# A change to a kernel

A Trainium2 kernel in raw Bass. Each change is traced through the code before it is run; then its result is given, and at the end why.

## The inputs

From the reference program:

~~~python
D_MODEL = 1024
BATCH = 1
SEQ = 256
DEPTH = 2
HEAD_DIM = 64
EPS = 1e-6
DA_HEADS = 4
DA_QK = HEAD_DIM
DA_V = 2 * HEAD_DIM
DA_WIDTH = DA_HEADS * DA_V
Q_BLOCK = 128
ROPE_THETA = 500000.0
ROT_DIM = HEAD_DIM // 4
SC_WIDTH = 256
SC_GROUPS = 4
CONV_W = 3
GLA_HEADS = 4
GLA_DK = 32
GLA_DV = 64
GLA_KW = GLA_HEADS * GLA_DK
GLA_VW = GLA_HEADS * GLA_DV
GLA_GATE_RANK = 16
GLA_GATE_TEMP = 16.0
GLA_CHUNK = 64
MIX_WIDTH = DA_WIDTH + SC_WIDTH + GLA_VW
IN_SIZES = (DA_HEADS * 2 * DA_QK, DA_HEADS * 2 * DA_QK, DA_WIDTH,
            SC_WIDTH, SC_WIDTH, SC_WIDTH,
            GLA_KW, GLA_KW, GLA_VW, GLA_VW, GLA_GATE_RANK)
IN_WIDTH = 3088
PEER_HEADS = 8
PEER_NKEYS = 128
PEER_EXPERTS = PEER_NKEYS * PEER_NKEYS
PEER_HALF = 128
PEER_QDIM = 2 * PEER_HALF
PEER_TOPK = 16
PEER_TOKEN_BLOCK = 128
GRID_W = 64
CTX_LEN = 256
N_MOD = 6
NORM_EPS = 1e-6
LN_EPS = 1e-5
A_WIDTH = 3 * D_MODEL // 4
A_HEAD_DIM = 64
A_HEADS = A_WIDTH // A_HEAD_DIM
A_RANK_W = 64
A_RANK_A = 64
def setup_inputs(seed=0):
    out = dict(first_inputs(seed))
    for name, value in second_inputs(seed + 1).items():
        if name != "x":
            out[name + "_2"] = value
    return out
def setup_inputs(seed=0):
    import zlib
    import numpy as np
    out = dict(_drawn_inputs(seed))
    spreads = {}
    factors = {'diff_norm': 2.687,
     'gla_norm': 3.771,
     'norm_ffn': 3.918,
     'l0_norm1_2': 4.778,
     'l0_w2_2': 7.631,
     'l0_a0_2': 4.387,
     'l0_lnx_g_2': 29.627,
     'l0_lnx_b_2': 29.146,
     'l0_norm2_2': 12.306,
     'l1_mod_b_2': 3.251,
     'l1_norm1_2': 8.0,
     'l1_q_norm_2': 8.0,
     'l1_k_norm_2': 8.0,
     'l1_dw_b_2': 64.0,
     'l1_cn_g_2': 64.0,
     'l1_cn_b_2': 64.0,
     'l1_norm2_2': 35.703,
     'norm_f_2': 7.949}
    for name, (base, spread) in spreads.items():
        noise = np.random.default_rng([zlib.crc32(name.encode()), seed]).standard_normal(out[name].shape)
        drawn = base * np.exp(spread * noise) if base else spread * noise
        out[name] = jnp.asarray(drawn.astype(out[name].dtype))
    for name, factor in factors.items():
        out[name] = (out[name] * factor).astype(out[name].dtype)
    return out
~~~

## The kernel

This version passes the check below. Parts that the changes do not touch are left out, as marked.

~~~python
from contextlib import ExitStack, contextmanager
from itertools import chain
import numpy as np
import concourse.bass as bass
from concourse import mybir
F32 = mybir.dt.float32
U32 = mybir.dt.uint32
I32 = mybir.dt.int32
ALU = mybir.AluOpType
ACT = mybir.ActivationFunctionType
AX_X = mybir.AxisListType.X
P = 128
# ... lines 13 to 21 left out
PK_H, PK_KEYS, PK_TOP = 8, 128, 16
# ... lines 23 to 30 left out
CH = 32
# ... lines 32 to 45 left out
    row, col = p[:, None] % CH, np.arange(CH)[None, :]
# ... lines 47 to 66 left out
    same = p[:, None] // 64 == p[None, :] // 64
# ... lines 68 to 78 left out
def stage(nc, *signals):
# ... lines 80 to 89 left out
def linker(engine, sem):
    count = [0]
# ... lines 92 to 96 left out
def view(ap, *dims, off=0):
    return bass.AP(ap.tensor, ap.offset + off, [list(ap.ap[0])] + [list(d) for d in dims])
# ... lines 99 to 102 left out
        self.ps = ps
# ... lines 104 to 113 left out
        self.chunk_of = tiles["chunk_of"]
# ... lines 115 to 121 left out
    tiles = {name: ctx.enter_context(nc.sbuf_tensor(f"c_{name}", [P, consts[name].shape[1]], F32)) for name in names}
    with stage(nc, "consts_in") as (block, consts_in):
        @block.sync
        def _(sp):
            for name in names:
                sp.dma_start(tiles[name][:], consts[name]).then_inc(consts_in, 16)
            sp.wait_ge(consts_in, 16 * len(names))
    return tiles
def setup(nc, ctx, consts):
    tiles = load_consts(nc, ctx, consts, [name for name in consts if name not in MIXER_CONSTS])
    banks = [ctx.enter_context(nc.psum_tensor(f"bank{i}", [P, 512], F32)) for i in range(8)]
    return Core(banks, tiles)
def norm_stage(nc, c, X, T, gain, H, HT, mods=(), early=()):
    per = T // max(len(mods), 1)
    with ExitStack() as s:
# ... lines 137 to 139 left out
        st = s.enter_context(nc.sbuf_tensor(f"st{_n[0]}", [P, 4, T], F32))
# ... lines 141 to 208 left out
def linear_stage(nc, c, W, n_chunks, width, lhs, T, put, rows=P, gate=None, first=None):
# ... lines 210 to 212 left out
    with ExitStack() as s:
        wb = [first if b == 0 and first is not None else s.enter_context(nc.sbuf_tensor(f"wb{_n[0]}_{b}", [P, kt, width], F32))
              for b in range(nb)]
        tmp = s.enter_context(nc.sbuf_tensor(f"gated{_n[0]}", [P, width], F32)) if gate else None
        with stage(nc, "w_in0", "w_in1", "w_free0", "w_free1", "sums0", "sums1", "banks_free0", "banks_free1", "dve_step",
# ... lines 218 to 223 left out
            def _(sp):
                load_all(sp, load, w_in, pairs, n_chunks, first)
# ... lines 226 to 247 left out
            def _(dve):
                dve.sem_inc(banks_free[0], 1)
                dve.sem_inc(banks_free[1], 1)
                def store(i, b):
                    for t in range(T):
                        dve.wait_ge(sums[b], i * T + t + 1)
                        src = c.ps[b * 4 + t][0:rows, 0:width]
                        if gate:
# ... lines 256 to 259 left out
                            src = tmp[:]
# ... lines 261 to 270 left out
def linear_t_stage(nc, c, W, n_chunks, blocks, HT, tokens, put, first=None):
# ... lines 272 to 284 left out
            def _(sp):
                load_all(sp, load, w_in, pairs, n_chunks, first)
# ... lines 287 to 329 left out
        def _(pe):
            for n, (src, dst) in enumerate(jobs):
                k = src.shape[0]
                pe.transpose(slot(n, dst.shape[0]), src, c.ident[0:k, 0:k]).then_inc(turned, 1)
        @block.scalar
        def _(act):
            for n, (src, dst) in enumerate(jobs):
                if (n // 4) % 2 == 0:
                    act.wait_ge(turned, min(n - n % 4 + 4, len(jobs)))
                    act.copy(dst, slot(n, dst.shape[0])).then_inc(act_stored, 1)
        @block.vector
        def _(dve):
            for n, (src, dst) in enumerate(jobs):
                if (n // 4) % 2 == 1:
                    dve.wait_ge(turned, min(n - n % 4 + 4, len(jobs)))
                    dve.tensor_copy(dst, slot(n, dst.shape[0])).then_inc(dve_stored, 1)
PK_CHUNK = 4
PARTS = ((0, 0, 2), (0, 2, 4), (0, 4, 8), (1, 0, 4), (1, 4, 8))
# ... lines 348 to 356 left out
        self.at = 0
# ... lines 358 to 370 left out
    for _ in range(n):
        next(steps, None)
def peer(nc, c, X, H, w_q, room, per_head, u, v, base, gate_row=None):
# ... lines 374 to 377 left out
    with ExitStack() as s:
# ... lines 379 to 388 left out
        row = room.part(SLOTS)
# ... lines 390 to 404 left out
        with stage(nc, "keys_turned", "keys_out", "projected", "queries_out", "scored", "scores_out", "step", "shifted",
# ... lines 406 to 411 left out
            def _(sp):
                for n in range(1, CHUNKS):
                    sp.dma_start(w_q_chunk(ring, n), W[:, :, n * PK_CHUNK * P:(n + 1) * PK_CHUNK * P]).then_inc(w_in[n], 16)
# ... lines 415 to 436 left out
            def _(pe):
# ... lines 438 to 453 left out
                def score(p):
                    t, first, last = PARTS[p]
# ... lines 456 to 475 left out
            def _(act):
                def queries(*heads):
                    for h in heads:
                        act.wait_ge(projected, h + 1)
                        act.copy(QT[:, 2 * h:2 * h + 2, :].rearrange("p a b -> p (a b)"), c.ps[h % 4][:]).then_inc(queries_out, 1)
                def scores(p):
                    t, first, last = PARTS[p]
# ... lines 483 to 488 left out
                def exps(p):
                    t, first, last = PARTS[p]
                    act.wait_ge(shifted, p + 1)
                    act.activation(shift[:, t, first:last], shift[:, t, first:last], ACT.Exp).then_inc(exped, 1)
# ... lines 493 to 509 left out
            def _(dve):
# ... lines 511 to 537 left out
                def search(p):
                    t, first, last = PARTS[p]
                    nh = last - first
                    hs, rows = slice(first, last), slice(2 * first, 2 * last)
                    slots, off = slice(first * PK_TOP, last * PK_TOP), first * 2 * PK_TOP
# ... lines 543 to 589 left out
                def dot(t, n):
                    m = t * SLOTS + n
                    dve.wait_ge(landed[m % RING], 16 * (m // RING + 1))
                    dve.tensor_tensor_reduce(out=ring[:, m % RING, :], in0=ring[:, m % RING, :], in1=H[:, t, :],
                                             scale=1.0, scalar=0.0, op0=ALU.mult, op1=ALU.add,
# ... lines 595 to 611 left out
                def sums(t):
                    for n in range(SLOTS):
                        m = (T + t) * SLOTS + n
                        to = acc[:, n % 2, :]
# ... lines 616 to 667 left out
            def _(sp):
                sp.dma_start(pos[:], positions).then_inc(pos_in, 16)
# ... lines 670 to 688 left out
            def _(act):
                act.wait_ge(reduced, 1)
                act.activation(ROPE[:], ang[:], ACT.Sin)
# ... lines 692 to 708 left out
        def _(act):
            act.wait_ge(mean_sq, 1)
            act.activation(st[:, 2 * n:3 * n], st[:, n:2 * n], ACT.Sqrt).then_inc(root, 1)
def first_block(nc, c, I, X, scratch, consts):
    T = 2
    with ExitStack() as fb:
# ... lines 715 to 720 left out
        with nc.Fori(0, 2) as L:
            def row(name):
                return I[name][bass.ds(L, 1)].rearrange("a d -> (a d)")
            with ExitStack() as mx:
# ... lines 725 to 732 left out
                with ExitStack() as s:
                    first = s.enter_context(nc.sbuf_tensor("w_in_first", [P, KT, IN1 // 8], F32))
# ... lines 735 to 755 left out
def differential_attention(nc, c, I, L, LC, ROPE, PR, O, MT):
    with ExitStack() as s:
# ... lines 758 to 765 left out
        SM = sb("SM", [P, 2, 2, 2 * P])
# ... lines 767 to 775 left out
            def _(sp):
                for n, name in enumerate(("lam_q1", "lam_k1", "lam_q2", "lam_k2")):
                    sp.dma_start(LV[:, n, :], bcast_row(I[name][bass.ds(L, 1)].rearrange("a d -> (a d)"), P)).then_inc(vec_in, 16)
                sp.dma_start(gain[:], bcast_row(I["diff_norm"][bass.ds(L, 1)].rearrange("a d -> (a d)"), P)).then_inc(vec_in, 16)
                sp.wait_ge(vec_in, 80)
            @block.scalar
            def _(act):
                act.wait_ge(dotted, 2)
                act.activation(lst[:, 2:4], lst[:, 0:2], ACT.Exp).then_inc(exped, 1)
# ... lines 785 to 807 left out
        with nc.Fori(0, DA_HEADS) as h:
            with stage(nc, "q_staged", "scored", "dve_step", "shifted", "exped", "a_ready", "a_turned", "at_stored", "summed") as (
# ... lines 810 to 851 left out
                def _(act):
# ... lines 853 to 857 left out
                    for b in range(2):
                        act.wait_ge(a_turned, 2 * b + 2)
                        act.copy(AT[:, b], c.ps[2 + b][:, 0:2 * P].rearrange("p (a b) -> p a b", a=2)).then_inc(at_stored, 1)
# ... lines 861 to 882 left out
def gla(nc, c, I, L, PR, OG, MT, scratch, early):
    E = GLA_DV
    S_ = 2 * P
    with ExitStack() as s:
# ... lines 887 to 904 left out
        PARTS = 8
        EP = E // PARTS
        with stage(nc, "w_in", "v_out", "gated", "neg_ready", "act_step", "soft_ready", "dve_step", "alpha_ready", "kv_ready",
# ... lines 908 to 928 left out
            def _(pool):
                for n in range(1, PARTS):
                    outer(pool, n).then_inc(kv_ready, 1)
            @block.tensor
            def _(pe):
                pe.wait_ge(w_in, 48)
                pe.matmul(c.ps[0][:, 0:S_], w2[:], LT[:], start=True, stop=True).then_inc(gated, 1)
                for n in range(PARTS):
                    pe.wait_ge(q_done, n + 1)
# ... lines 938 to 944 left out
            def _(dve):
# ... lines 946 to 954 left out
                for n in range(PARTS):
# ... lines 956 to 960 left out
                    dve.scalar_tensor_tensor(part(n), part(n), GLA_DK ** -0.5, view(GQ[:], [0, EP], [1, S_]),
                                             ALU.mult, ALU.mult).then_inc(q_done, 1)
# ... lines 963 to 966 left out
            def _(act):
# ... lines 968 to 972 left out
                act.activation(al[:, 0, :], al[:, 3, :], ACT.Exp, scale=-1.0 / 16.0).then_inc(alpha_ready, 1)
# ... lines 974 to 976 left out
            def _(sp):
                sp.dma_start(*early).then_inc(early_in, 16)
                sp.wait_ge(early_in, 16)
            @block.scalar
            def _(act):
                act.activation(sq[:].rearrange("p (t n) -> p t n", t=2), PR[:, :, COL_GR:COL_GR + 4 * E], ACT.Sigmoid).then_inc(sig, 1)
            @block.vector
            def _(dve):
                link = linker(dve, dve_step)
                dve.wait_ge(sig, 1)
                s3 = sq[:].rearrange("p (t n) -> p t n", t=2)
                link(dve.tensor_tensor(s3, s3, PR[:, :, COL_GR:COL_GR + 4 * E], ALU.mult))
                link(dve.tensor_tensor(OGb[:], OGb[:], s3, ALU.mult))
# ... lines 990 to 1003 left out
            def _(sp):
                sp.dma_start(cond[0:8, :], I["c_ctx"].rearrange("(k p) -> k p", p=P)).then_inc(cond_in, 16)
                sp.dma_start(cond[8:16, :], I["c"].rearrange("b (k p) -> (b k) p", p=P)).then_inc(cond_in, 16)
                sp.dma_start(out[:], bcast_row(bias, 2)).then_inc(bias_in, 16)
                sp.wait_ge(bias_in, 16)
            @block.scalar
            def _(act):
                act.wait_ge(cond_in, 32)
                act.activation(sil[:], cond[:], ACT.Sigmoid).then_inc(sig, 1)
            @block.vector
            def _(dve):
                dve.wait_ge(sig, 1)
                dve.tensor_tensor(sil[:], sil[:], cond[:], ALU.mult).then_inc(silu_done, 1)
# ... lines 1017 to 1022 left out
            def _(sp):
                sp.dma_start(rows_out, out[:]).then_inc(rows_stored, 16)
                sp.wait_ge(rows_stored, 16)
# ... lines 1026 to 1056 left out
                def _(sp):
                    for q in range(nq):
                        sp.dma_start(GR[:, q, :], bcast_row(mod_row(q + layer, 2), P)).then_inc(gate_in, 16)
                    sp.wait_ge(gate_in, 16 * nq)
# ... lines 1061 to 1077 left out
def rwkv_fourier(nc, c, w, HT, Z, CP, W_first, first_scope):
    S_ = 4 * P
    NB = A_BLK
    with ExitStack() as s:
# ... lines 1082 to 1084 left out
        with ExitStack() as s2:
            rows = s2.enter_context(nc.sbuf_tensor("rw_rows", [96, P], F32))
            at = {}
            with stage(nc, "rows_in") as (block, rows_in):
                @block.sync
                def _(sp):
                    r = 0
                    for name, n in (("shift_prev", 21), ("shift_next", 21), ("w0", 12), ("a0", 12), ("k_k", 6), ("k_a", 6),
                                    ("r_k", 6), ("lnx_g", 6), ("lnx_b", 6)):
                        src = w(name)
                        if len(src.shape) == 2:
                            src = src.rearrange("a b -> (a b)")
                        sp.dma_start(rows[r:r + n, :], src.rearrange("(n p) -> n p", p=P)).then_inc(rows_in, 16)
# ... lines 1098 to 1115 left out
                def _(dve):
                    link = linker(dve, dve_step)
                    link(dve.tensor_tensor(SHC[:], CP[:, 0:21], CP[:, 21:42], ALU.add))
                    link(dve.tensor_scalar(SHC[:], SHC[:], -1.0, 1.0, ALU.mult, ALU.add))
# ... lines 1120 to 1137 left out
                    def _(act):
                        for n in range(3):
                            act.wait_ge(shifted, n + 1)
                            act.copy(Z[:, bass.ds(g * 3 + n, 1), :].rearrange("p a b -> p (a b)"),
                                     t1[:, n].rearrange("p q t -> p (q t)"))
# ... lines 1143 to 1153 left out
                def _(sp):
                    sp.dma_start(W2[:], w("w2").rearrange("d r n -> (d r) n")).then_inc(w2_in, 16)
                    sp.dma_start(A2[:], w("a2").rearrange("d r n -> (d r) n")).then_inc(w2_in, 16)
                    sp.wait_ge(w2_in, 32)
# ... lines 1158 to 1172 left out
                def _(pe):
                    for b in range(NB):
                        pe.wait_ge(squared, b + 1)
                        pe.matmul(c.ps[b][:], c.ones64[:], sq[:, b, :], start=True, stop=True).then_inc(summed, 1)
                @block.scalar
                def _(act):
                    act.activation(Z[:, 18, :], Z[:, 18, :], ACT.Tanh)
                    act.activation(Z[:, 20, :], Z[:, 20, :], ACT.Sigmoid)
                    for b in range(NB):
                        act.wait_ge(summed, b + 1)
                        act.activation(sq[:, b, :], c.ps[b][:], ACT.Sqrt).then_inc(root, 1)
# ... lines 1184 to 1187 left out
def rwkv_group(nc, c, d, g, Z, KK, BON, W2, A2, CP, KAC, HB, at, OUT):
    S_ = 4 * P
    NB = A_BLK
    NC = S_ // CH
    GB = 2
    order = reverse if d else forward
    def flat(buf, n, rows=slice(0, P)):
        return buf[rows, bass.ds(n, 1), :].rearrange("p a b -> p (a b)")
    with ExitStack() as s:
        def sb(name, shape, dt=F32):
            return s.enter_context(nc.sbuf_tensor(f"g{d}_{name}", shape, dt))
        def sb_in(scope, name, shape):
            return scope.enter_context(nc.sbuf_tensor(f"g{d}_{name}", shape, F32))
        RPs = sb("RPs", [P, GB, S_])
        YPs = sb("YPs", [P, GB, S_])
        MTs = sb("MTs", [P, NC, GB, 64])
        Gs = sb("Gs", [P, NC, GB, 64])
        with ExitStack() as s2:
            def st(name, shape, dt=F32):
                return s2.enter_context(nc.sbuf_tensor(f"g{d}_{name}", shape, dt))
            AR = st("AR", [P, 2, S_])
# ... lines 1209 to 1211 left out
            tok = st("tok", [P, 4, 4, P])
            with nc.Fori(0, GB) as lb:
                b = g * GB + lb
                with ExitStack() as s3:
# ... lines 1216 to 1226 left out
                    with stage(nc, "staged", "projected", "sig_done", "dve_step", "kd_done", "summed", "cum_done", "exps") as (
                            block, staged, projected, sig_done, dve_step, kd_done, summed, cum_done, exps):
                        @block.scalar
                        def _(act):
                            act.copy(wd[:, 0, :], W2[:, bass.ds(b * P, P)]).then_inc(staged, 1)
                            act.copy(wd[:, 1, :], A2[:, bass.ds(b * P, P)]).then_inc(staged, 1)
# ... lines 1233 to 1239 left out
                            act.activation(e_neg[:], cum[:], ACT.Exp, scale=-1.0).then_inc(exps, 1)
# ... lines 1241 to 1250 left out
                        def _(dve):
# ... lines 1252 to 1278 left out
                            link(dve.tensor_tensor(forward(BK[:, 1, :]), order(kd[:]), forward(e_neg[:]), ALU.mult))
                            for n in range(2):
                                dve.tensor_tensor(BKh[:, n, :].rearrange("p (c t) -> p c t", t=CH),
                                                  BK[:, n, :].rearrange("p (c t) -> p c t", t=CH),
                                                  view(e_now[:], [CH, NC], [0, CH], off=CH - 1), ALU.mult)
                            link(dve.tensor_tensor(MTs[:, :, bass.ds(lb, 1), :].rearrange("p c a k -> p c (a k)"), view(c.eye64[:], [0, NC], [1, 64]),
                                                   view(e_now[:], [CH, NC], [0, 64], off=CH - 1), ALU.mult))
                with ExitStack() as s4:
# ... lines 1287 to 1316 stand in the diff
                        def _(pe):
                            for g in range(2):
                                hp = side(g)
                                for t in range(4):
                                    for q in range(4):
                                        qp, tt = slice(CH * q, CH * (q + 1)), slice(t * P + CH * q, t * P + CH * (q + 1))
                                        pe.matmul(c.ps[2 + g][qp, t * CH:(t + 1) * CH], AR[hp, 0, tt], BK[hp, 0, tt],
                                                  start=True, stop=True, tile_position=(64 * g, CH * q))
                                        for n in range(2):
                                            ins = pe.matmul(c.ps[g][qp, t * P + n * 64:t * P + (n + 1) * 64], BK[hp, n, tt],
                                                            AR[hp, :, tt], start=True, stop=True, tile_position=(64 * g, CH * q))
# ... lines 1328 to 1342 stand in the diff
                                for n, src in enumerate((AR[:, 0, tt], BKh[:, 0, tt], BKh[:, 1, tt], VR[:, tt])):
                                    ins = pe.transpose(c.ps[4 + t][:, n * P:(n + 1) * P], src, c.ident[:])
                                ins.then_inc(turned, 1)
                            level(0)
                            turn(0)
                            turn(1)
                            level(1)
# ... lines 1350 to 1392 stand in the diff
                                for t in range(4):
                                    m_to, g_to = slice(t * 64, (t + 1) * 64), slice((4 + t) * 64, (5 + t) * 64)
                                    for g in range(2):
                                        pe.matmul(c.ps[4 + q][side(g), m_to], UA[qp, 4 * g + t, side(1 - g)], tok[qp, t, 1, side(g)],
                                                  start=True, stop=True, tile_position=(CH * q, 64 * g))
                                    for g in range(2):
                                        pe.matmul(c.ps[4 + q][side(g), g_to], tok[qp, t, 1, side(g)], UA[qp, 4 * g + t, side(g)],
                                                  start=True, stop=False, tile_position=(CH * q, 64 * g))
                                    for g in range(2):
                                        ins = pe.matmul(c.ps[4 + q][side(g), g_to], tok[qp, t, 2, side(g)], tok[qp, t, 3, side(g)],
                                                        start=False, stop=True, tile_position=(CH * q, 64 * g))
# ... lines 1404 to 1427 stand in the diff
                            square(1)
                            store_turned(2)
                            store_turned(3)
                            square(2)
                            act.wait_ge(tok_out, 4)
                            for g in range(2):
                                js = slice(4 * g, 4 * g + 4)
                                act.copy(BB[:, js, side(1 - g)], tok[:, :, 0, side(g)]).then_inc(b_out, 1)
# ... lines 1436 to 1473 stand in the diff
                                dve.tensor_tensor(CM[:, js, 2, :], four(c.ps[2 + g][:, 0:P]), view(c.chunk_lower[:], [0, 4], [1, CH]),
                                                  ALU.mult)
                                link(dve.tensor_tensor(SM[:, js].rearrange("p a b c -> p a (b c)"), four(c.ps[g][:]),
                                                       view(c.chunk_masks[:], [0, 4], [1, 4 * CH]), ALU.mult))
                                link(dve.tensor_tensor(CM[:, js, 0, :], SM[:, js, 0, :], view(c.chunk_half[:], [0, 4], [1, CH]),
                                                       ALU.mult))
# ... lines 1480 to 1497 stand in the diff
                            for g in range(2):
# ... lines 1499 to 1507 stand in the diff
                                dve.tensor_tensor(m, m, c.ps[4 + q][:, 0:256].rearrange("p (c k) -> p c k", k=64), ALU.add)
                                gq = Gs[:, q:NC:4, bass.ds(lb, 1), :].rearrange("p c a k -> p c (a k)")
                                dve.tensor_copy(gq, c.ps[4 + q][:, 256:512].rearrange("p (c k) -> p c k", k=64))
        SS = sb("SS", [P, NC + 1, GB, 64])
        with stage(nc, "zeroed", "moved", "stepped", "read_out", "dve_step") as (
                block, zeroed, moved, stepped, read_out, dve_step):
            @block.tensor
            def _(pe):
                for n in range(NC):
                    pe.wait_ge(zeroed, 1) if n == 0 else pe.wait_ge(stepped, 2 * n)
                    for h in range(2):
                        hp = slice(64 * h, 64 * h + 64)
# ... lines 1520 to 1523 left out
                    for k in range(GB):
                        for h in range(2):
                            hp = slice(64 * h, 64 * h + 64)
# ... lines 1527 to 1530 left out
            def _(dve):
                link = linker(dve, dve_step)
                dve.memset(SS[:, 0], 0.0).then_inc(zeroed, 1)
                for n in range(NC):
                    for h in range(2):
                        hp = slice(64 * h, 64 * h + 64)
                        dve.wait_ge(moved, 2 * n + h + 1)
                        dve.tensor_tensor(SS[hp, n + 1], c.ps[2 * (n % 2) + h][hp, 0:GB * 64].rearrange("p (a b) -> p a b", a=GB),
                                          Gs[hp, n], ALU.add).then_inc(stepped, 1)
                dve.wait_ge(read_out, 1)
                for k in range(GB):
                    for h in range(2):
                        hp = slice(64 * h, 64 * h + 64)
# ... lines 1544 to 1549 left out
def rwkv_finish(nc, c, w, Z, BON, CP, at, OUT):
    S_ = 4 * P
    def flat(buf, n):
        return buf[:, bass.ds(n, 1), :].rearrange("p a b -> p (a b)")
    with ExitStack() as s:
# ... lines 1555 to 1562 left out
            def _(sp):
                sp.dma_start(G2[:], w("g2")).then_inc(g2_in, 16)
                sp.wait_ge(g2_in, 16)
        with nc.Fori(0, A_BLK // 2) as pair:
            with stage(nc, "staged", "y_ready", "mean", "sq_ready", "var", "var_ready", "root", "gated", "dve_step") as (
                    block, staged, y_ready, mean, sq_ready, var, var_ready, root, gated, dve_step):
                @block.scalar
                def _(act):
                    for i in range(2):
                        act.copy(gs[:, i], G2[:, bass.ds((pair * 2 + i) * P, P)]).then_inc(staged, 1)
                    for i in range(2):
                        act.wait_ge(var_ready, i + 1)
                        act.activation(rt[:, i], rt[:, i], ACT.Sqrt).then_inc(root, 1)
# ... lines 1576 to 1587 left out
                def _(dve):
                    link = linker(dve, dve_step)
                    for i in range(2):
                        dve.tensor_copy(y[:, i], flat(OUT, pair * 2 + i)).then_inc(y_ready, 1)
# ... lines 1592 to 1608 left out
def fourier_mix(nc, c, F, OUT):
    with ExitStack() as s:
        PQ = s.enter_context(nc.sbuf_tensor("PQ", [P, 4, 2, SEQ], F32))
        with stage(nc, "over_t", "stored", "over_c", "dve_step") as (block, over_t, stored, over_c, dve_step):
            jobs = [(q, m) for q in range(2) for m in range(2)]
# ... lines 1614 to 1626 left out
            def _(act):
                for j in range(4):
                    act.wait_ge(over_t, j + 1)
                    act.copy(PQ[:, j].rearrange("p a b -> p (a b)"), c.ps[j][:]).then_inc(stored, 1)
            @block.vector
            def _(dve):
                for j, (q, m) in enumerate(jobs):
                    dve.wait_ge(over_c, j + 1)
                    dve.tensor_copy(OUT[:, 6 + m, q * SEQ:(q + 1) * SEQ], c.ps[4 + j][:, 0:SEQ]).then_inc(dve_step, 1)
def attention_conv(nc, c, w, HT, PR, CW_columns, W_first, first_scope):
    NQ, NKV, DH = 12, 4, 64
    COLK, COLV, COLU = 768, 1024, 1280
    with ExitStack() as s:
# ... lines 1640 to 1652 left out
        with ExitStack() as s2:
# ... lines 1654 to 1658 left out
            with stage(nc, "gain_in", "copied", "copied_k") as (block, gain_in, copied, copied_k):
                @block.sync
                def _(sp):
                    sp.dma_start(qk_gain[:, 0, :], bcast_row(w("q_norm"), P)).then_inc(gain_in, 16)
                    sp.dma_start(qk_gain[:, 1, :], bcast_row(w("k_norm"), P)).then_inc(gain_in, 16)
                    sp.wait_ge(gain_in, 32)
                @block.vector
                def _(dve):
                    dve.tensor_copy(QN[:], PR[:, 2:4, 0:NQ * DH]).then_inc(copied, 1)
                @block.scalar
                def _(act):
                    act.copy(KN[:], PR[:, :, COLK:COLK + NKV * DH]).then_inc(copied_k, 1)
# ... lines 1671 to 1694 left out
        with ExitStack() as s2:
            qs = s2.enter_context(nc.sbuf_tensor("at_qs", [DH, 3, 2 * P], F32))
            SM = s2.enter_context(nc.sbuf_tensor("at_SM", [P, 6, 4 * P], F32))
            AT = s2.enter_context(nc.sbuf_tensor("at_AT", [P, 2, 4, P], F32))
            st = s2.enter_context(nc.sbuf_tensor("at_st", [P, 4, 6], F32))
            scale = DH ** -0.5
            units = [(j, b) for j in range(3) for b in range(2)]
            with nc.Fori(0, NKV) as g:
                with stage(nc, "q_staged", "scored", "dve_step", "shifted", "exped", "turned", "at_stored", "summed") as (
                        block, q_staged, scored, dve_step, shifted, exped, turned, at_stored, summed):
                    @block.tensor
                    def _(pe):
# ... lines 1707 to 1716 left out
                        for u in range(6):
# ... lines 1718 to 1722 left out
                            ins.then_inc(turned, 1)
# ... lines 1724 to 1727 left out
                    def _(act):
                        for u in range(6):
                            act.wait_ge(shifted, u + 1)
                            act.activation(SM[:, u, :], c.ps[u][:], ACT.Exp, bias=st[:, 1, u:u + 1], scale=scale,
                                           accum_out=st[:, 2, u:u + 1]).then_inc(exped, 1)
                    @block.vector
                    def _(dve):
                        link = linker(dve, dve_step)
                        dve.tensor_copy(qs[:], QT[:, bass.ds(g * 3, 3), :]).then_inc(q_staged, 1)
                        for u in range(6):
                            dve.wait_ge(scored, u + 1)
                            link(dve.tensor_reduce(st[:, 0, u:u + 1], c.ps[u][:], AX_X, ALU.max))
                            dve.tensor_scalar(st[:, 1, u:u + 1], st[:, 0, u:u + 1], -scale, None, ALU.mult).then_inc(shifted, 1)
# ... lines 1741 to 1745 left out
                        for u in range(6):
                            dve.wait_ge(turned, u + 1)
# ... lines 1748 to 1768 left out
            def _(sp):
                sp.dma_start(rows[0:TAPS, :], w("dw_w")[:, 0:P]).then_inc(rows_in, 16)
                sp.dma_start(rows2[:], w("dw_w")[:, P:2 * P]).then_inc(rows_in, 16)
                for n, name in enumerate(("dw_b", "cn_g", "cn_b")):
                    sp.dma_start(rows[TAPS + 2 * n:TAPS + 2 * n + 2, :], w(name).rearrange("(n p) -> n p", p=P)).then_inc(rows_in, 16)
                sp.wait_ge(rows_in, 80)
            @block.scalar
            def _(act):
                act.activation(Y0[:], PR[:, 2:4, COLU + 256:COLU + 512], ACT.Sigmoid).then_inc(sig, 1)
            @block.vector
            def _(dve):
                dve.memset(YT[:], 0.0).then_inc(zeroed, 1)
                dve.wait_ge(sig, 1)
                dve.tensor_tensor(Y0[:], Y0[:], PR[:, 2:4, COLU:COLU + 256], ALU.mult).then_inc(glu, 1)
# ... lines 1783 to 1827 left out
            def _(act):
                act.wait_ge(var_ready, 1)
                act.activation(rt2[:], rt2[:], ACT.Sqrt).then_inc(root, 1)
                act.wait_ge(normed, 2)
                act.activation(q2[:], acc[:], ACT.Sigmoid).then_inc(sig, 1)
# ... lines 1833 to 1839 left out
            def _(sp):
                sp.dma_start(X[:, 2:4, :], I["x"].rearrange("b (t p) d -> p (b t) d", p=P)).then_inc(x_in, 16)
                sp.dma_start(X[:, 0:2, :], I["ctx"].rearrange("b (t p) d -> p (b t) d", p=P)).then_inc(x_in, 16)
                sp.wait_ge(x_in, 32)
# ... lines 1844 to 1850 left out
            def _(sp):
                sp.dma_start(out.rearrange("b (t p) d -> p (b t) d", p=P), lat).then_inc(stored, 16)
                sp.wait_ge(stored, 16)
# ... lines 1854 to 1857 left out
    arrays, I, consts = {}, {}, {}
# ... lines 1859 to 1873 left out
~~~

## The check

Each version is built for the chip and then run in the instruction-level simulator with its race detector on. The run must end, and the outputs must be finite and agree with the reference within bounds. A version can fail by a data race, a semaphore race, a deadlock, NaN or inf, wrong values, a read of memory that it has not written, or a refusal by the build. The simulator fills memory that was never written with NaN and refuses most reads of bytes that still belong to an earlier tile. The race detector takes semaphore waits and drains, with what follows from them, as order. Queue order serves between TensorE's matmuls and transposes, except in the row-tile case below; on another engine it does not order a compute instruction's write after an earlier compute instruction's read, whatever the distance. It also counts as data races, when nothing orders them, two engines on one PSUM bank and 32-partition quadrant, reads included; two matmuls from different row tiles of one tiling mode into one bank and quadrant; and two Pool instructions in which different Q7 cores both read or both write the same 16 partitions, the cores being counted from each operand's start partition. A wait on an engine's compute instruction covers its earlier compute instructions. Most reads of SBUF or PSUM bytes last written under another tensor's name are refused, padding included.

## Change 1, to the kernel above

~~~diff
--- before.py
+++ after.py
@@ -1287,30 +1287,26 @@
                     SM = sb_in(s4, "SM", [P, 8, 4, CH])
                     CM = sb_in(s4, "CM", [P, 8, 3, CH])
                     EM = sb_in(s4, "EM", [P, 8, CH])
-                    BD = sb_in(s4, "BD", [P, 8, 2, 4, CH])
-                    EB = sb_in(s4, "EB", [P, 8, 4, CH])
-                    SB = sb_in(s4, "SB", [P, 3, 8, 4, CH])
                     BB = sb_in(s4, "BB", [P, 8, P])
                     UA = sb_in(s4, "UA", [P, 8, P])
                     LEVELS = 4
-                    with stage(nc, "products", "masked", "spread_dve", "spread_act", "e_spread", "b_spread", "r_spread",
-                               "level_done", "squares_out", "x_done", "turned", "tok_out", "b_done", "b_out", "w_done", "w_out",
+                    with stage(nc, "products", "masked", "level_done", "squares_out", "x_added",
+                               "turned", "tok_out", "b_done", "b_out", "w_done", "w_out",
                                "z_done", "z_out", "ub", "ub_out", "yr", "r_out", "q_done", "dve_step") as (
-                            block, products, masked, spread_dve, spread_act, e_spread, b_spread, r_spread,
-                            level_done, squares_out, x_done, turned, tok_out, b_done, b_out, w_done, w_out,
-                            z_done, z_out, ub, ub_out, yr, r_out, q_done, dve_step):
+                            block, products, masked, level_done, squares_out, x_added, turned, tok_out,
+                            b_done, b_out, w_done, w_out, z_done, z_out, ub, ub_out, yr, r_out, q_done, dve_step):
                         def jobs(g):
                             return [(4 * g + t, t) for t in range(4)]
                         def side(g):
                             return slice(64 * g, 64 * g + 64)
                         def lines(g, first, step, count):
                             return view(CM[:], [3 * CH, 4], [step * CH, count], [1, CH], off=(12 * g + first) * CH)
+                        def chunk_columns(ap, q):
+                            return ap.rearrange("p (t q n) -> p t q n", t=4, q=4)[:, :, q, :]
                         def bank_lines(g, first, step, count):
                             return view(c.ps[g][:], [P, 4], [step * CH, count], [1, CH], off=first * CH)
-                        def spread_lines(g, m, count, a):
-                            return view(BD[:], [2 * P, 4], [P, count], [1, CH], off=(8 * g + m) * P + a * CH)
-                        def weights(m):
-                            return m.rearrange("p a b -> p (a b)")
+                        def chunks(g):
+                            return [(j, t, slice(CH * q, CH * (q + 1)), q) for j, t in jobs(g) for q in range(4)]
                         def four(ap):
                             return ap.rearrange("p (a b) -> p a b", a=4)
                         @block.tensor
@@ -1328,15 +1324,22 @@
                                 ins.then_inc(products, 1)
                             def level(n):
                                 for g in range(2):
-                                    pe.wait_ge(spread_dve, 2 * n + g + 1)
-                                    pe.wait_ge(spread_act, 2 * n + g + 1)
-                                    first, last = ((0, 1), (0, 2), (1, 2), (1, 2))[n]
-                                    for j, t in jobs(g):
-                                        ins = pe.matmul(c.ps[g][:, t * P + first * CH:t * P + last * CH], weights(BD[:, j, 1]),
-                                                        CM[:, j, first:last, :], start=True, stop=True)
+                                    if n == 0:
+                                        pe.wait_ge(masked, g + 1)
+                                    else:
+                                        pe.wait_ge(squares_out, 2 * (n - 1) + g + 1)
+                                    if n >= 2:
+                                        pe.wait_ge(x_added, 2 * (n - 2) + g + 1)
+                                    for j, t, qp, q in chunks(g):
+                                        def times(bank, to, left, right):
+                                            return pe.matmul(c.ps[bank][qp, to:to + CH], CM[qp, j, left, :], CM[qp, j, right, :],
+                                                             start=True, stop=True, tile_position=(CH * q, CH * q))
+                                        if n < LEVELS - 2:
+                                            times(g, t * P, 2, 0)
                                         if n < LEVELS - 1:
-                                            ins = pe.matmul(c.ps[g][:, t * P + 2 * CH:t * P + 3 * CH], weights(BD[:, j, 0]),
-                                                            CM[:, j, 2, :], start=True, stop=True)
+                                            ins = times(g, t * P + 2 * CH, 0, 2)
+                                        if n:
+                                            ins = times(2 + g, t * CH, 2, 1)
                                     ins.then_inc(level_done, 1)
                             def turn(t):
                                 tt = slice(t * P, (t + 1) * P)
@@ -1350,43 +1353,40 @@
                             turn(2)
                             turn(3)
                             level(2)
-                            pe.wait_ge(b_spread, 1)
                             pe.wait_ge(tok_out, 4)
                             for g in range(2):
-                                for j, t in jobs(g):
-                                    ins = pe.matmul(c.ps[4 + g][:, t * 64:(t + 1) * 64], weights(SB[:, 1, j]),
-                                                    tok[:, t, 3, side(g)], start=True, stop=True)
+                                for j, t, qp, q in chunks(g):
+                                    ins = pe.matmul(c.ps[4 + g][qp, t * 64:(t + 1) * 64], SM[qp, j, 2, :],
+                                                    tok[qp, t, 3, side(g)], start=True, stop=True, tile_position=(CH * q, CH * q))
                                 ins.then_inc(b_done, 1)
                             level(3)
+                            def times(bank, g, left, right, signal):
+                                for j, t, qp, q in chunks(g):
+                                    ins = pe.matmul(c.ps[bank][qp, t * P:(t + 1) * P], left(qp, j), right[qp, j, :],
+                                                    start=True, stop=True, tile_position=(CH * q, CH * q))
+                                ins.then_inc(signal, 1)
                             for g in range(2):
-                                pe.wait_ge(spread_dve, 2 * LEVELS + g + 1)
-                                pe.wait_ge(spread_act, 2 * LEVELS + g + 1)
+                                pe.wait_ge(x_added, 5 + g)
                                 pe.wait_ge(b_out, 2 * g + 2)
-                                for j, t in jobs(g):
-                                    ins = pe.matmul(c.ps[2 + g][:, t * P:(t + 1) * P], weights(BD[:, j, 0]), BB[:, j, :],
-                                                    start=True, stop=True)
-                                ins.then_inc(w_done, 1)
-                            pe.wait_ge(e_spread, 1)
+                                times(2 + g, g, lambda qp, j: CM[qp, j, 1, :], BB, w_done)
                             for g in range(2):
                                 pe.wait_ge(w_out, g + 1)
-                                for j, t in jobs(g):
-                                    ins = pe.matmul(c.ps[4 + g][:, t * P:(t + 1) * P], weights(EB[:, j]), UA[:, j, :],
-                                                    start=True, stop=True)
-                                ins.then_inc(z_done, 1)
+                                times(4 + g, g, lambda qp, j: EM[qp, j, :], UA, z_done)
                             for g in range(2):
                                 pe.wait_ge(z_out, g + 1)
-                                for j, t in jobs(g):
-                                    ins = pe.matmul(c.ps[6 + g][:, t * P:(t + 1) * P], weights(BD[:, j, 0]), BB[:, j, :],
-                                                    start=True, stop=True)
-                                ins.then_inc(ub, 1)
-                            pe.wait_ge(r_spread, 2)
-                            for g in range(2):
-                                pe.wait_ge(ub_out, g + 1)
-                                for j, t in jobs(g):
-                                    tt = slice(t * P, (t + 1) * P)
-                                    pe.matmul(c.ps[g][:, tt], UA[:, j, :], weights(SB[:, 0, j]), start=True, stop=True)
-                                    ins = pe.matmul(c.ps[2][side(g), tt], tok[:, t, 3, side(g)], weights(SB[:, 2, j]),
-                                                    start=True, stop=True)
+                                times(6 + g, g, lambda qp, j: CM[qp, j, 1, :], BB, ub)
+                            pe.wait_ge(ub_out, 2)
+                            for q in range(4):
+                                qp = slice(CH * q, CH * (q + 1))
+                                for g in range(2):
+                                    for j, t in jobs(g):
+                                        y, r = slice(t * CH, t * CH + CH), slice(P + t * CH, P + t * CH + CH)
+                                        pe.matmul(c.ps[q][side(g), y], UA[qp, j, side(g)], SM[qp, j, 1, :], start=True, stop=False,
+                                                  tile_position=(CH * q, 64 * g))
+                                        pe.matmul(c.ps[q][side(g), y], tok[qp, t, 3, side(g)], SM[qp, j, 3, :], start=False, stop=True,
+                                                  tile_position=(CH * q, 64 * g))
+                                        ins = pe.matmul(c.ps[q][side(g), r], UA[qp, j, side(1 - g)], SM[qp, j, 1, :],
+                                                        start=True, stop=True, tile_position=(CH * q, 64 * g))
                                 ins.then_inc(yr, 1)
                             for q in range(4):
                                 qp = slice(CH * q, CH * (q + 1))
@@ -1404,24 +1404,14 @@
                                 ins.then_inc(q_done, 1)
                         @block.scalar
                         def _(act):
-                            def spread(g, m, first, count):
-                                for a in (2, 3):
-                                    ins = act.activation(spread_lines(g, m, count, a), lines(g, first, 2, count), ACT.Copy,
-                                                         scale=c.chunk_of[:, a:a + 1])
-                                ins.then_inc(spread_act, 1)
                             def square(n):
-                                m, first, count = (0, 0, 2) if n < LEVELS - 2 else (1, 2, 1)
+                                first, count = (0, 2) if n < LEVELS - 2 else (2, 1)
                                 for g in range(2):
                                     act.wait_ge(level_done, 2 * n + g + 1)
                                     act.copy(lines(g, first, 2, count), bank_lines(g, first, 2, count)).then_inc(squares_out, 1)
-                                    act.wait_ge(squares_out, 2 * n + g + 1)
-                                    spread(g, m, first, count)
                             def store_turned(t):
                                 act.wait_ge(turned, t + 1)
                                 act.copy(tok[:, t], four(c.ps[4 + t][:])).then_inc(tok_out, 1)
-                            for g in range(2):
-                                act.wait_ge(masked, g + 1)
-                                spread(g, 0, 0, 2)
                             square(0)
                             store_turned(0)
                             store_turned(1)
@@ -1436,38 +1426,17 @@
                                 act.wait_ge(b_done, g + 1)
                                 act.copy(BB[:, js, side(g)], four(c.ps[4 + g][:, 0:256])).then_inc(b_out, 1)
                             for g in range(2):
-                                act.wait_ge(x_done, g + 1)
-                                spread(g, 0, 1, 1)
-                            for g in range(2):
                                 act.wait_ge(w_done, g + 1)
                                 act.copy(UA[:, 4 * g:4 * g + 4, :], four(c.ps[2 + g][:])).then_inc(w_out, 1)
-                            for g in range(2):
-                                act.wait_ge(yr, g + 1)
-                                hp, other = side(g), side(1 - g)
-                                act.copy(flat(YPs, lb, hp), c.ps[g][hp, :])
-                                act.copy(flat(RPs, lb, hp), c.ps[g][other, :]).then_inc(r_out, 1)
-                        @block.gpsimd
-                        def _(pool):
-                            of = view(c.chunk_of[:], [0, 8], [1, 4], [0, CH])
-                            def spread(to, m, signal):
-                                src = view(SM[:], [4 * CH, 8], [0, 4], [1, CH], off=m * CH)
-                                pool.tensor_tensor(to, src, of, ALU.mult).then_inc(signal, 1)
-                            pool.wait_ge(masked, 2)
-                            spread(SB[:, 1], 2, b_spread)
-                            pool.tensor_tensor(EB[:], view(EM[:], [CH, 8], [0, 4], [1, CH]), of, ALU.mult).then_inc(e_spread, 1)
-                            spread(SB[:, 0], 1, r_spread)
-                            spread(SB[:, 2], 3, r_spread)
+                            for q in range(4):
+                                act.wait_ge(yr, q + 1)
+                                act.copy(chunk_columns(flat(YPs, lb), q), c.ps[q][:, 0:P].rearrange("p (t n) -> p t n", t=4)).then_inc(r_out, 1)
                         @block.vector
                         def _(dve):
                             link = linker(dve, dve_step)
-                            def spread(g, m, first, count):
-                                for a in (0, 1):
-                                    ins = dve.tensor_scalar(spread_lines(g, m, count, a), lines(g, first, 2, count),
-                                                            c.chunk_of[:, a:a + 1], None, ALU.mult)
-                                ins.then_inc(spread_dve, 1)
                             def add_x(g):
                                 x = lines(g, 1, 1, 1)
-                                return dve.tensor_tensor(x, x, bank_lines(g, 1, 1, 1), ALU.add)
+                                return dve.tensor_tensor(x, x, view(c.ps[2 + g][:], [CH, 4], [1, CH]), ALU.add)
                             for g in range(2):
                                 dve.wait_ge(products, g + 1)
                                 js = slice(4 * g, 4 * g + 4)
@@ -1480,18 +1449,10 @@
                                 dve.tensor_tensor(EM[:, js, :], SM[:, js, 0, :], CM[:, js, 0, :], ALU.subtract)
                                 dve.tensor_tensor(CM[:, js, 1, :], CM[:, js, 0, :], view(c.chunk_eye[:], [0, 4], [1, CH]),
                                                   ALU.add).then_inc(masked, 1)
-                                spread(g, 0, 0, 2)
-                            for n in range(LEVELS - 1):
+                            for n in range(1, LEVELS):
                                 for g in range(2):
-                                    dve.wait_ge(squares_out, 2 * n + g + 1)
-                                    if n:
-                                        add_x(g)
-                                    spread(g, *((0, 0, 2) if n < LEVELS - 2 else (1, 2, 1)))
-                            for g in range(2):
-                                dve.wait_ge(level_done, 2 * LEVELS - 2 + g + 1)
-                                add_x(g).then_inc(x_done, 1)
-                                dve.wait_ge(x_done, g + 1)
-                                spread(g, 0, 1, 1)
+                                    dve.wait_ge(level_done, 2 * n + g + 1)
+                                    add_x(g).then_inc(x_added, 1)
                             for g in range(2):
                                 dve.wait_ge(z_done, g + 1)
                                 dve.tensor_copy(BB[:, 4 * g:4 * g + 4, :], four(c.ps[4 + g][:])).then_inc(z_out, 1)
@@ -1499,9 +1460,10 @@
                                 dve.wait_ge(ub, g + 1)
                                 ua = UA[:, 4 * g:4 * g + 4, :]
                                 dve.tensor_tensor(ua, ua, four(c.ps[6 + g][:]), ALU.add).then_inc(ub_out, 1)
-                            dve.wait_ge(r_out, 2)
-                            dve.tensor_tensor(flat(YPs, lb), flat(YPs, lb), c.ps[2][:], ALU.add)
-                            dve.tensor_tensor(flat(RPs, lb), flat(RPs, lb), AR[:, 1, :], ALU.add)
+                            for q in range(4):
+                                dve.wait_ge(r_out, q + 1)
+                                dve.tensor_tensor(chunk_columns(flat(RPs, lb), q), chunk_columns(AR[:, 1, :], q),
+                                                  c.ps[q][:, P:2 * P].rearrange("p (t n) -> p t n", t=4), ALU.add)
                             for q in range(4):
                                 dve.wait_ge(q_done, q + 1)
                                 m = MTs[:, q:NC:4, bass.ds(lb, 1), :].rearrange("p c a k -> p c (a k)")
~~~

### Trace

1. The diff, hunk by hunk.
- Hunk 1 drops `BD`, `EB`, `SB` and the semaphores `spread_dve`, `spread_act`, `e_spread`, `b_spread`, `r_spread`, `x_done`. It adds `x_added`, `chunk_columns` and `chunks`.
- Hunk 2: `level(n)` uses 32×32 tiles at `(CH*q, CH*q)`, reads `CM` directly, writes banks g and 2+g, and waits on `masked`, `squares_out`, `x_added`.
- Hunk 3: the b, w, z and ub products use the same diagonal tiles (banks 4+g, 2+g, 4+g, 6+g). The `yr` products go to bank q, columns 0:128 and 128:256.
- Hunks 4 and 5: the ScalarE spreads and the Pool block go. ScalarE copies bank q into `YPs`. `add_x` reads bank 2+g.
- Hunk 6: the VectorE spreads go; `add_x` runs for n = 1..3 and increments `x_added`.
- Hunk 7: `RPs` becomes `AR[:, 1, :]` plus bank q columns 128:256.

2. Counts. `masked` reaches 2, `level_done` 8, `squares_out` 6, `x_added` 6, `yr` 4, `r_out` 4. Each has a single incrementing engine.
- Level 0 waits `masked` 1, 2.
- Level 1 waits `squares_out` 1, 2, from `square(0)`, which needs `level_done` 1, 2.
- Level 2 waits `squares_out` 3, 4 and `x_added` 1, 2, which need `level_done` 3, 4.
- Level 3 waits `squares_out` 5, 6 and `x_added` 3, 4, which need `level_done` 5, 6.
- The w products wait `x_added` 5, 6, which need `level_done` 7, 8.
- `pe.wait_ge(tok_out, 4)` needs `store_turned(3)`, behind `square(1)` on ScalarE and `turn(3)` on TensorE, both issued earlier.
Every wait points backward, so no cycle forms.

3. Do diagonal tiles collide? Row tile q writes `c.ps[bank][qp, ...]`: q = 0 partitions 0:32, q = 3 partitions 96:128. The Trainium skill, "PSUM — Partial Sum Buffer", quotes a warning that row tiles cannot share a bank at once, and measures the fault for one bank and quadrant. The check counts bank and quadrant. Within a phase each quadrant has one row tile. Operands and output start at partition 32q, matching `tile_position`.

4. Bank g in the levels. `products` fills it; VectorE reads it into `SM` before the instruction that increments `masked`, and a wait covers earlier instructions. Level 0 writes columns t·128+0:32 and t·128+64:96, exactly what `bank_lines(g, 0, 2, 2)` reads. Level 2 writes only +64:96, and `square(2)` reads `(2, 1)`. Each rewrite follows the `squares_out` count of the previous read. All groups are `start=True, stop=True`.

5. Bank 2+g. VectorE's masking read precedes `masked` g+1, waited at level 0. Level 1 writes columns t·32, 0:128 in all, on four quadrants; `view(c.ps[2 + g][:], [CH, 4], [1, CH])` reads 0:128. Levels 2 and 3 rewrite after `x_added`, and the w product after `x_added` 5+g. ScalarE reads bank g while VectorE reads bank 2+g, which are separate banks.

6. `CM` lines. ScalarE overwrites lines 0 and 2 after `level_done` 2n+g+1, which covers TensorE's reads. VectorE's reads of line 0 for `EM` and line 1 precede `masked`, hence level 0, hence `square(0)`. `add_x` rewrites line 1 after `level_done`, which follows the previous writer through `masked` or `x_added`. The removed `act.wait_ge(squares_out, ...)` guarded only the spread. The removed `e_spread` and `b_spread` waits guarded `EB` and `SB`; `EM` and `SM` are written before `masked` 2, waited at level 0.

7. Same algebra? `BD[:, j, 0]` was line 0 and `BD[:, j, 1]` line 2, spread block-diagonally. The old level 0 formed line2ᵀ·line0 and line0ᵀ·line2: now `times(g, t*P, 2, 0)` and `times(g, t*P + 2*CH, 0, 2)`. Level 1 adds line2ᵀ·line1: `times(2 + g, t*CH, 2, 1)`. Level 2 drops the first product; level 3 keeps only the last, so `ins` is always bound. The w and ub weights were line 1, and remain `CM[qp, j, 1, :]`. `SB[:, 1]` was `SM` index 2, `SB[:, 0]` index 1, `SB[:, 2]` index 3; the new indices agree.

8. Banks 4 to 7. The b products write bank 4+g, columns 0:256, after `tok_out` 4. ScalarE reads them under `b_done`. The z products wait `w_out` g+1, incremented by a ScalarE copy later than those reads. VectorE overwrites `BB` after `z_done`, which covers the w reads. The ub products take bank 6+g, free since `tok_out` 4. The final products into bank 4+q stand behind `pe.wait_ge(ub_out, 2)`, which covers VectorE's reads of all four banks.

9. The `yr` products. Bank q is written by row tile q alone, tiles 32×64. Banks 0 and 1 were last read by `square(2)` (`squares_out` 5, 6, waited). Banks 2 and 3 were last read by the `UA` copies (`w_out` 1, 2, waited). Does `start=True` on r spoil y? For g = 0, t = 0: y = 0:32 starts, the `tok` product accumulates and ends the group, then r = 128:160 clears bits, not data. For t = 3: y = 96:128, r = 224:256. No group is open at another's start. Old `YPs[hp]` came from rows `side(g)` of UAᵀ·SM1 plus tokᵀ·SM3, and `RPs[hp]` from rows `other`; `UA[qp, j, side(g)]` and `side(1 - g)` reproduce this.

10. Evacuation. ScalarE reads bank q after `yr` q+1; VectorE reads the same bank after `r_out` q+1, so the two reads are ordered. TensorE is by then on bank q+1 or later. `chunk_columns` gives column t·128+q·32+n, the token order of the old `tt`. Four values of q cover all 512 columns of `YPs` and `RPs`. One PSUM input per VectorE instruction, fp32 throughout.

11. Operand shapes. In `add_x`, `x` has dims [128, 4, 1, 32] and the PSUM view [128, 4, 32]: 128 elements per partition in the same order. Whether the builder demands equal rank, the Trainium skill does not say; the printed lines show no refusal. SBUF use shrinks. The body of `stage` is left out.

12. Weighing. No unordered access, unmet wait, unwritten read or change of algebra was found. The riskiest new access is the set of row-tiled writes into one bank, closed by the output slice `[qp, ...]` that gives each row tile its own quadrant. Next is the pair of reads of bank q, closed by `dve.wait_ge(r_out, q + 1)`. The rank difference of step 11 remains a lesser, unproven doubt. The version should pass.

Verdict before the run: it passes the check (chance of passing: 78 in 100).

### Result

The version passed the check. It also gave the right result on a Trainium2 chip.

## Why change 1 passed

A near version failed with a data race:

~~~text
PsumBankConflict: PSUM bank conflict (core 0): PE WRITE(bank0) and the earlier PE WRITE(bank0) both use PSUM bank 0, partitions 0-31, and nothing orders them: the earlier instruction is PE instruction #2054 and engine PE is only synchronized with PE instructions through #2037. PSUM collision: two Tensor Engine matmuls from different row tiles (stationary operands at SBUF partitions 0 and 32, tiling mode 32x128) write the same PSUM bank quadrant (partitions 0-127 and 0-127) without ordering. The PE array runs different row tiles of one tiling mode concurrently; on trn2 this is NRT error 1004 (PSUM_COLLISION) at 4 or more fp32 columns per matmul and silently wrong sums at 1-2 columns.
[cut]
~~~

From that version to this one (the hunks that bear on the fault; 3 others are left out):

~~~diff
--- before.py
+++ after.py
@@ -1374,12 +1376,16 @@
                                 pe.wait_ge(z_out, g + 1)
                                 times(6 + g, g, lambda qp, j: CM[qp, j, 1, :], BB, ub)
-                            for g in range(2):
-                                pe.wait_ge(ub_out, g + 1)
-                                for j, t, qp, q in chunks(g):
-                                    cols = slice(t * P + CH * q, t * P + CH * (q + 1))
-                                    pe.matmul(c.ps[g][:, cols], UA[qp, j, :], SM[qp, j, 1, :], start=True, stop=True,
-                                              tile_position=(CH * q, 0))
-                                    ins = pe.matmul(c.ps[2][side(g), cols], tok[qp, t, 3, side(g)], SM[qp, j, 3, :],
-                                                    start=True, stop=True, tile_position=(CH * q, 64 * g))
+                            pe.wait_ge(ub_out, 2)
+                            for q in range(4):
+                                qp = slice(CH * q, CH * (q + 1))
+                                for g in range(2):
+                                    for j, t in jobs(g):
+                                        y, r = slice(t * CH, t * CH + CH), slice(P + t * CH, P + t * CH + CH)
+                                        pe.matmul(c.ps[q][side(g), y], UA[qp, j, side(g)], SM[qp, j, 1, :], start=True, stop=False,
+                                                  tile_position=(CH * q, 64 * g))
+                                        pe.matmul(c.ps[q][side(g), y], tok[qp, t, 3, side(g)], SM[qp, j, 3, :], start=False, stop=True,
+                                                  tile_position=(CH * q, 64 * g))
+                                        ins = pe.matmul(c.ps[q][side(g), r], UA[qp, j, side(1 - g)], SM[qp, j, 1, :],
+                                                        start=True, stop=True, tile_position=(CH * q, 64 * g))
                                 ins.then_inc(yr, 1)
                             for q in range(4):
~~~

The easiest place to break was the `yr` products, where the row tile changes with q but the output is not confined to quadrant q. The deciding rule is stated in the near version's message: two matmuls from different row tiles of one tiling mode may not write one bank and quadrant without ordering. The Trainium skill, "PSUM — Partial Sum Buffer", reports the same collision as measured. It also quotes a wider warning about the whole bank, which the message narrows to the quadrant.

The near version wrote `c.ps[g][:, cols]` with `tile_position=(CH * q, 0)` for all four q. For g = 0, the matmuls for q = 0 and q = 1 take `UA[qp, j, :]` from partitions 0 and 32 as 32x128 tiles, and both cover partitions 0-127 of bank 0. This is likely the pair in the message. Their `cols` are disjoint, which does not help.

This version writes `c.ps[q][side(g), y]` and `c.ps[q][side(g), r]`, so bank q has one row tile. The diagonal products share a bank, but `[qp, ...]` gives each row tile its own quadrant. The original kernel used untiled matmuls here. The chip run also gave the right result.

The trace in hindsight. Step 9 decided it: "Bank q is written by row tile q alone" is the property that the near version lacked. Step 3 closed the diagonal products under the same rule. Step 12 ranked the diagonal writes as riskiest, while the near version broke at the `yr` products. The pass settles the doubt of step 11: the build accepts the [128, 4, 1, 32] and [128, 4, 32] operands of `add_x`. Steps 2 to 10 rested on the left-out bodies of `stage` and `linker`, and step 7 compared old and new indices without the left-out mask constants.

To carry over. When an untiled matmul is split into row tiles with `tile_position`, list bank and quadrant of every output per row tile. Unordered matmuls from different row tiles of one tiling mode need separate banks or separate quadrants; disjoint columns of one bank are not enough.
